# A change to a kernel

A Trainium2 kernel in raw Bass for eight cores. Each change is traced through the code before it is run; then its result is given, and at the end why.

## The inputs

From the reference program:

~~~python
D_MODEL = 2048
BATCH = 4
SEQ = 2048
DEPTH = 1
CHUNK = 64
HG_HEADS = 8
HG_DK = 128
HG_DV = 128
HG_WIDTH = HG_HEADS * HG_DV
AT_HEADS = 16
AT_DH = 64
AT_WIDTH = AT_HEADS * AT_DH
LEFT_CHUNKS = 8
BAND = (LEFT_CHUNKS + 1) * CHUNK
REL_CLIP = 256
N_REL = 2 * REL_CLIP + 1
D_FF = 4 * D_MODEL
N_BRANCH = 2
EPS = 1e-6
D_IN = 4 * HG_WIDTH + 3 * AT_WIDTH + N_BRANCH * D_MODEL
SPLIT_POINTS = (HG_WIDTH, 2 * HG_WIDTH, 3 * HG_WIDTH, 4 * HG_WIDTH,
                4 * HG_WIDTH + AT_WIDTH, 4 * HG_WIDTH + 2 * AT_WIDTH, 4 * HG_WIDTH + 3 * AT_WIDTH)
def setup_inputs(seed: int = 0) -> dict:
    key = jax.random.key(seed)
    ks = jax.random.split(key, 13)
    f32 = jnp.float32
    x = jax.random.normal(ks[0], (BATCH, SEQ, D_MODEL), f32)
    w_in = jax.random.normal(ks[1], (DEPTH, D_MODEL, D_IN), f32) * D_MODEL ** -0.5
    lb_logits = jax.random.normal(ks[2], (DEPTH + 1, HG_WIDTH), f32)
    hg_norm_w = 1.0 + 0.02 * jax.random.normal(ks[3], (DEPTH, HG_DV), f32)
    rel_bias = 0.1 * jax.random.normal(ks[4], (DEPTH, AT_HEADS, N_REL), f32)
    w_branch_a = jax.random.normal(ks[5], (DEPTH, HG_WIDTH, D_MODEL), f32) * HG_WIDTH ** -0.5
    w_branch_b = jax.random.normal(ks[6], (DEPTH, AT_WIDTH, D_MODEL), f32) * AT_WIDTH ** -0.5
    w_out = jax.random.normal(ks[7], (DEPTH, D_MODEL, D_MODEL), f32) * D_MODEL ** -0.5
    norm_mix_w = 1.0 + 0.02 * jax.random.normal(ks[8], (DEPTH, D_MODEL), f32)
    norm_mlp_w = 1.0 + 0.02 * jax.random.normal(ks[9], (DEPTH, D_MODEL), f32)
    w_up = jax.random.normal(ks[10], (DEPTH, D_MODEL, D_FF), f32) * D_MODEL ** -0.5
    w_down = jax.random.normal(ks[11], (DEPTH, D_FF, D_MODEL), f32) * D_FF ** -0.5
    norm_final_w = 1.0 + 0.02 * jax.random.normal(ks[12], (D_MODEL,), f32)
    return {"x": x, "w_in": w_in, "lb_logits": lb_logits, "hg_norm_w": hg_norm_w,
            "rel_bias": rel_bias, "w_branch_a": w_branch_a, "w_branch_b": w_branch_b,
            "w_out": w_out, "norm_mix_w": norm_mix_w, "norm_mlp_w": norm_mlp_w,
            "w_up": w_up, "w_down": w_down, "norm_final_w": norm_final_w}
~~~

## The kernel

This version passes the check below. Parts that the changes do not touch are left out, as marked.

~~~python
from contextlib import ExitStack
import numpy as np
import concourse.bass as bass
import concourse.mybir as mybir
from concourse.bass_utils import run_bass_kernel_spmd
F32 = mybir.dt.float32
BF16 = mybir.dt.bfloat16
AF = mybir.ActivationFunctionType
ALU = mybir.AluOpType
NEG = -30000.0
EPS = 1e-6
QS = 128.0 ** -0.5
SC = 64.0 ** -0.5
SB_LO = 16512
SB_HI = 229344
class Lay:
    def __init__(self, nc):
        self.nc = nc
        self.off = SB_LO
    def room(self, nbytes):
        at = (self.off + 63) // 64 * 64
        self.off = at + nbytes
        assert self.off <= SB_HI, self.off
        return at
# ... lines 25 to 37 left out
def build_nc():
    nc = bass.Bass("TRN2", target_bir_lowering=False)
    def din(name, shape):
        return nc.dram_tensor(name, shape, F32, kind="ExternalInput").ap()
# ... lines 42 to 58 left out
    out_d = nc.dram_tensor("out", [1024, 2048], F32, kind="ExternalOutput").ap()
    L = Lay(nc)
    ident_f = L.put("ident_f", [128], F32)
    ident_b = L.put("ident_b", [128], BF16)
# ... lines 63 to 86 left out
    xn = [L.put("xn_%s" % c, [2048], BF16) for c in "ab"]
# ... lines 88 to 133 left out
    PT = [L.put("PT_%s" % c, [640], BF16) for c in "abc"]
# ... lines 135 to 142 left out
    u2T = uT_own
    wmlp = L.put("wmlp_s", [2048], F32)
    hn = [L.put("hn_%s" % c, [2048], BF16) for c in "ab"]
# ... lines 146 to 148 left out
    rstd5 = L.put("rstd5", [8], F32)
    rr = [L.put("rr_%s" % c, [512], F32) for c in "ab"]
    ssq7 = L.put("ssq7", [8], F32)
    sd7 = L.put("sd7", [8], F32)
    rstd7 = L.put("rstd7", [8], F32)
    slots.append(L.put("wslot_d", [16, 512], BF16, at=H_off))
    hid = [L.put("hid_%s" % c, [4, 1024], BF16, at=H_off + 16384 + 8192 * i) for i, c in enumerate("ab")]
    wrep = L.put("wrep", [2048], F32, at=top3)
    ost = [L.put("ost_%s" % c, [2048], F32, at=H_off + 32768 + 8192 * i) for i, c in enumerate("abcd")]
    U_F, U_HG, U_AT, U_GT, U_OUT, U_MLP, NU = 2, 4, 12, 20, 36, 41, 73
    def slot_of(u):
        if u < 40:
            return u % 3
        if u == 40:
            return 0
        return (2, 1, 3, 0)[(u - U_MLP) % 4]
    w_count = []
    held = [0, 0, 0, 0]
# ... lines 167 to 169 left out
    def t_before(n):
        return 15 * (n // 2) + 8 * (n % 2)
    with ExitStack() as es:
        ps = es.enter_context(nc.psum_tensor("ps", [128, 4096], F32))
        bk = [ps[:, 512 * i:512 * (i + 1)] for i in range(8)]
        def sem(name):
            return es.enter_context(nc.semaphore(name))
        w_in_s = [sem("w_landed_%s" % c) for c in "abcd"]
        c_dma, c_pool, c_dve, c_act = sem("c_dma"), sem("c_pool"), sem("c_dve"), sem("c_act")
        x_in = [sem("x_in_%s" % c) for c in "abcd"]
        wmix_in = sem("wmix_in")
        n_ssq, n_sd, n_rstd, n_xn, n_tp, n_ea, n_ed = [sem("n_" + c) for c in ("ssq", "sd", "rstd", "xn", "tp", "ea", "ed")]
        v_p, v_a, v_d = sem("v_p"), sem("v_a"), sem("v_d")
        hp_f, hp_tr, hp_s = sem("hp_f"), sem("hp_tr"), sem("hp_s")
        ha_th, ha_kt = sem("ha_th"), sem("ha_kt")
        hd_g, hd_P, hd_k, hd_s, hd_one = sem("hd_g"), sem("hd_P"), sem("hd_k"), sem("hd_s"), sem("hd_one")
        (p_q, p_f, p_g, p_tr, p_u, p_A, p_o, p_ms) = [sem("p_" + c) for c in ("q", "f", "g", "tr", "u", "A", "o", "ms")]
        (a_th, a_sq, a_sg, a_lg, a_eb, a_en, a_tok, a_os, a_ln, a_rs) = [
            sem("a_" + c) for c in ("th", "sq", "sg", "lg", "eb", "en", "tok", "os", "ln", "rs")]
        (d_g, d_bb, d_kT, d_qT, d_As, d_T, d_om) = [sem("d_" + c) for c in ("g", "bb", "kT", "qT", "As", "T", "om")]
        l_sb, l_ya = sem("l_sb"), sem("l_ya")
        rbt_in = sem("rbt_in")
        t_qk, t_v, t_s, t_o, t_t = [sem("t_" + c) for c in ("qk", "v", "s", "o", "t")]
        ta_qk, td_qk, ta_v, ta_p, ta_y, td_s, td_r, td_y, td_i, tp_z = [
            sem("t" + c) for c in ("a_qk", "d_qk", "a_v", "a_p", "a_y", "d_s", "d_r", "d_y", "d_i", "p_z")]
        g_p, ga_g, gd_a, gd_b, gd_m = sem("g_p"), sem("ga_g"), sem("gd_a"), sem("gd_b"), sem("gd_m")
        h_in = [sem("h_in_%d" % t) for t in range(8)]
        wmlp_in = sem("wmlp_in")
        o_p, o_d = sem("o_p"), sem("o_d")
        m_ssq, m_sd, m_rstd, m_hn, m_tp, m_ea, m_ed = [sem("m_" + c) for c in ("ssq", "sd", "rstd", "hn", "tp", "ea", "ed")]
        u_p, u_r, u_h, y_p, y_d = sem("u_p"), sem("u_r"), sem("u_h"), sem("y_p"), sem("y_d")
        f_w, f_sq2, f_sd2, f_rs2, f_o = sem("f_w"), sem("f_sq2"), sem("f_sd2"), sem("f_rs2"), sem("f_o")
        out_s = [sem("out_%s" % c) for c in "abcd"]
        def ublk(b):
            if b == 0:
                return uT_h0, 0
            if b == 1:
                return uT_h1, 0
            return uT_own, (b - 2) * 512
        def seg_of(u, s):
            f = slots[slot_of(u)].rearrange("p k c -> p (k c)")
            return [f[:, s * 2048 + k * 128:s * 2048 + (k + 1) * 128] for k in range(16)]
        def chain(e, out, lhs, rhs, done):
            for i in range(len(lhs)):
                ins = e.matmul(out, lhsT=lhs[i], rhs=rhs[i], start=i == 0, stop=i == len(lhs) - 1)
            ins.then_inc(done, 1)
        def sync_program(e):
            def x_tile(i):
                e.dma_start(out=xts[i % 4], in_=xw[i * 128:(i + 1) * 128, :]).then_inc(x_in[i % 4], 16)
            x_tile(0)
            e.dma_start(out=wmix, in_=wmix_d).then_inc(wmix_in, 16)
            for dst, src in ((lbl, lbl_d), (hgw, hgw_d), (crep, crep_d), (hb, hb_d)):
                e.dma_start(out=dst, in_=src).then_inc(c_dma, 16)
            for i in range(1, 16):
                if i >= 4:
                    e.wait_ge(n_xn, i - 3)
                x_tile(i)
            e.wait_ge(p_o, 16)
            e.wait_ge(p_u, 16)
            e.dma_start(out=rbt, in_=rbt_d).then_inc(rbt_in, 16)
            e.wait_ge(t_t, 8)
            e.wait_ge(ta_y, 8)
            e.wait_ge(td_y, 128)
            for t in range(6):
                e.dma_start(out=hres[:, t, :], in_=xw[1024 + t * 128:1152 + t * 128, :]).then_inc(h_in[t], 16)
            e.wait_ge(g_p, 128)
            for t in range(6, 8):
                e.dma_start(out=hres[:, t, :], in_=xw[1024 + t * 128:1152 + t * 128, :]).then_inc(h_in[t], 16)
            e.dma_start(out=wmlp, in_=wmlp_d).then_inc(wmlp_in, 16)
            e.wait_ge(m_hn, 8)
            e.dma_start(out=wrep, in_=wfin_d).then_inc(f_w, 16)
            for t in range(8):
                e.wait_ge(f_o, t + 1)
                e.dma_start(out=out_d[t * 128:(t + 1) * 128, :], in_=ost[t % 4]).then_inc(out_s[t % 4], 16)
            for s in out_s:
                e.wait_ge(s, 32)
        def weight_loads(e, u):
            sl, done = slots[slot_of(u)], w_in_s[slot_of(u)]
            if u < U_AT:
                w, i, n = (w_v, u, 8192) if u < U_F else (w_f, u - U_F, 8192) if u < U_HG else (w_hg, u - U_HG, 6144)
                e.dma_start(out=sl.rearrange("p k c -> p (k c)")[:, 0:n], in_=w[i, :, :]).then_inc(done, 16)
            elif u < U_GT:
                e.dma_start(out=sl.rearrange("p k c -> p (k c)")[:, 0:6144], in_=w_at[u - U_AT, :, :]).then_inc(done, 16)
            elif u < U_OUT:
                e.dma_start(out=sl.rearrange("p k c -> p (k c)")[:, 0:6144], in_=w_gate[u - U_GT, :, :]).then_inc(done, 16)
            elif u < U_MLP:
                e.dma_start(out=sl.rearrange("p k c -> p (k c)"), in_=w_out[(u - U_OUT) % 4, :, :]).then_inc(done, 16)
            else:
                w = w_up if (u - U_MLP) % 2 == 0 else w_down
                e.dma_start(out=sl.rearrange("p k c -> p (k c)"), in_=w[(u - U_MLP) // 2, :, :]).then_inc(done, 16)
        def wait_unit_used(e, u):
            if u < U_F:
                e.wait_ge(v_p, 31 + u)
            elif u < U_HG:
                e.wait_ge(hp_f, 8 * (u - U_F + 1))
            elif u < U_AT:
                e.wait_ge(p_g, 2 * (u - U_HG + 1))
            elif u < U_GT:
                e.wait_ge(t_v, 3 * (u - U_AT + 1))
            elif u < U_OUT:
                e.wait_ge(g_p, 8 * (u - U_GT + 1))
            elif u < U_MLP:
                e.wait_ge(o_p, {36: 4, 37: 28, 38: 24, 39: 20, 40: 32}[u])
            elif (u - U_MLP) % 2 == 0:
                e.wait_ge(u_p, 8 * ((u - U_MLP) // 2 + 1))
            else:
                e.wait_ge(y_p, 8 * ((u - U_MLP) // 2 + 1))
        def pool_program(e):
# ... lines 278 to 283 left out
            e.wait_ge(c_pool, 2)
            e.tensor_copy(ident_b, ident_f).then_inc(c_pool, 1)
            e.memset(eps_c, EPS).then_inc(c_pool, 1)
            e.memset(rmask, 1.0).then_inc(c_pool, 1)
# ... lines 288 to 344 left out
                weight_loads(e, u)
            for u in range(45, NU):
                wait_unit_used(e, u - 4)
                weight_loads(e, u)
        def pool_ya(e, n):
            e.wait_ge(d_om, n + 1)
            e.wait_ge(a_sg, n + 1)
            e.tensor_tensor(out=yaT[:, n // 2, (n % 2) * 512:(n % 2) * 512 + 512], in0=f_om[n % 2], in1=f_sg[n % 3],
                            op=ALU.mult).then_inc(l_ya, 1)
        def pe_transpose(e, i):
            e.wait_ge(n_xn, i + 1)
            for half, drained in ((0, n_ea), (1, n_ed)):
                if i:
                    e.wait_ge(drained, i)
                bt = bk[6 + half].bitcast(BF16)
                for f in range(8):
                    g = 8 * half + f
                    ins = e.transpose(out=bt[:, f * 128:(f + 1) * 128], in_=xn[i % 2][:, g * 128:(g + 1) * 128], identity=ident_b)
                ins.then_inc(n_tp, 1)
        def tile_cols(i):
            uT, t0 = ublk(i // 4)
            return uT, slice(t0 + (i % 4) * 128, t0 + (i % 4) * 128 + 128)
        def pe_values(e, i):
            uT, ts = tile_cols(i)
            e.wait_ge(n_ea, i + 1)
            e.wait_ge(n_ed, i + 1)
            for g in range(2):
                if i == 0:
                    e.wait_ge(w_in_s[slot_of(g)], w_count[g])
                if i >= 3:
                    e.wait_ge(v_d if g else v_a, i - 2)
                chain(e, bk[(2 * i + g) % 6], [uT[:, k, ts] for k in range(16)], [slots[slot_of(g)][:, k, :] for k in range(16)], v_p)
        def pe_norm(e):
            pe_transpose(e, 0)
            for i in range(16):
                if i + 1 < 16:
                    pe_transpose(e, i + 1)
                pe_values(e, i)
        def pe_hist_tr(e, m):
            e.wait_ge(hd_k, m + 1)
            if m >= 2:
                e.wait_ge(ha_kt, m - 1)
            elif m == 1:
                e.wait_ge(n_ea, 16)
            bt = bk[3 + 3 * (m % 2)].bitcast(BF16)
            for j in range(4):
                ins = e.transpose(out=bt[:, j * 128:(j + 1) * 128], in_=h_kh[m % 2][:, j * 128:(j + 1) * 128], identity=ident_b)
            ins.then_inc(hp_tr, 1)
        def pe_hist_s(e, m):
            h, b = m // 2, 1 - m % 2
            e.wait_ge(ha_kt, m + 1)
            if m % 2 == 0 and h >= 2:
                e.wait_ge(hd_s, h - 1)
            for j in range(4):
                ins = e.matmul(bk[4 + h % 2][:, 0:128], lhsT=h_kt[m % 2][:, j, :], rhs=V_hg[:, 4 * b + j, h * 128:(h + 1) * 128],
                               start=m % 2 == 0 and j == 0, stop=m % 2 == 1 and j == 3)
            ins.then_inc(hp_s, 1)
        def pe_hist(e):
            e.wait_ge(v_a, 16)
            e.wait_ge(v_d, 16)
            for m in range(16):
# ... lines 406 to 409 left out
                if m >= 3:
                    e.wait_ge(ha_th, m - 2)
                uT = uT_h1 if b else uT_h0
                chain(e, bk[m % 3], [slots[slot_of(u)][:, k, (h % 4) * 128:(h % 4 + 1) * 128] for k in range(16)],
                      [uT[:, k, :] for k in range(16)], hp_f)
                if m >= 2:
                    pe_hist_tr(e, m - 2)
                if m >= 3:
                    pe_hist_s(e, m - 3)
        def own_proj(e, n, s, b, done, part=(0, 16)):
            h, t0 = n // 2, (n % 2) * 512
            w = seg_of(U_HG + h, s)
            for k in range(*part):
                ins = e.matmul(bk[b], lhsT=w[k], rhs=uT_own[:, k, t0:t0 + 512], start=k == 0, stop=k == 15)
            if part[1] == 16:
                ins.then_inc(done, 1)
        def pe_f(e, n):
            if n % 2 == 0:
                e.wait_ge(w_in_s[slot_of(U_HG + n // 2)], w_count[U_HG + n // 2])
            if n:
                e.wait_ge(a_th, n)
            else:
                e.wait_ge(ha_th, 16)
            own_proj(e, n, 1, 0, p_f)
        def pe_q(e, n, part=(0, 16)):
            if n == 0:
                e.wait_ge(w_in_s[slot_of(U_HG)], w_count[U_HG])
                e.wait_ge(ha_th, 14)
            elif part[0] == 0:
                e.wait_ge(a_sq, n)
            own_proj(e, n, 0, 1, p_q, part)
        def pe_g(e, n):
            if n:
                e.wait_ge(a_sg, n)
            else:
                e.wait_ge(ha_th, 15)
            own_proj(e, n, 2, 2, p_g)
# ... lines 447 to 465 left out
        def pe_u(e, n):
            e.wait_ge(a_tok, n + 1)
            if n:
                e.wait_ge(d_T, t_before(n))
            h, b = n // 2, n % 2
            for c in range(8 - b):
                j, rows = c // 2, slice(c % 2 * 64, c % 2 * 64 + 64)
                ins = e.matmul(bk[5 + c % 2][:, j * 128:(j + 1) * 128], lhsT=b_tok[n % 2][rows, j, :],
                               rhs=V_hg[rows, 8 + 4 * b + j, h * 128:(h + 1) * 128], start=True, stop=True)
            ins.then_inc(p_u, 1)
# ... lines 476 to 488 left out
        def pe_ms(e, n):
            e.wait_ge(a_os, n + 1)
            if n < 15:
                e.wait_ge(d_As, n + 2)
            e.matmul(bk[4], lhsT=ones_b, rhs=b_os, start=True, stop=True).then_inc(p_ms, 1)
# ... lines 494 to 521 left out
        def pe_scores(e, j, n):
            v, qt, hh = 16 * j + n, n // 2, n % 2
            rows = slice(hh * 64, hh * 64 + 64)
            if v >= 3:
                e.wait_ge(ta_p, v - 2)
            for o in range(5):
                kt = qt + 4 - o
                out = bk[2 * (v % 3)][:, o * 128:(o + 1) * 128] if o < 3 else bk[2 * (v % 3) + 1][:, (o - 3) * 128:(o - 2) * 128]
                ins = e.matmul(out, lhsT=akT[rows, kt * 128:(kt + 1) * 128], rhs=aqT[rows, qt * 128:(qt + 1) * 128],
                               start=True, stop=True)
            ins.then_inc(t_s, 1)
# ... lines 533 to 585 left out
        def pe_gates(e):
# ... lines 587 to 589 left out
            for i in range(32):
                m, b, ts = i // 2, 4 * (i % 2), slice((i % 2) * 512, (i % 2) * 512 + 512)
                sl = slots[slot_of(U_GT + m)].rearrange("p k c -> p (k c)")[:, 0:6144].rearrange("p (k c) -> p k c", c=128)
                if i % 2 == 0:
                    e.wait_ge(w_in_s[slot_of(U_GT + m)], w_count[U_GT + m])
                if i >= 2:
                    e.wait_ge(ga_g, 2 * (i - 2) + 1)
                chain(e, bk[b], [sl[:, k, :] for k in range(16)], [uT_own[:, k, ts] for k in range(16)], g_p)
                if i >= 2:
                    e.wait_ge(ga_g, 2 * (i - 2) + 2)
                chain(e, bk[b + 1], [sl[:, 16 + k, :] for k in range(16)], [uT_own[:, k, ts] for k in range(16)], g_p)
                if i >= 2:
                    e.wait_ge(gd_a, i - 1)
                chain(e, bk[b + 2], [sl[:, 32 + k, :] for k in range(8)], [yaT[:, k, ts] for k in range(8)], g_p)
                if i >= 2:
                    e.wait_ge(gd_b, i - 1)
                chain(e, bk[b + 3], [sl[:, 40 + k, :] for k in range(8)], [ybT[:, k, ts] for k in range(8)], g_p)
        def out_group(i):
            if i < 16:
                return i % 4, U_OUT + i // 4
            return 4 + i % 4, (39, 38, 37, 40)[i // 4 - 4]
        def pe_out_group(e, i):
            t, u = out_group(i)
            sl = slots[slot_of(u)]
            if i % 4 == 0:
                e.wait_ge(w_in_s[slot_of(u)], w_count[u])
            if i >= 6:
                e.wait_ge(o_d, i - 5)
            chain(e, bk[i % 6], [mergedT[:, k, t * 128:(t + 1) * 128] for k in range(16)], [sl[:, k, :] for k in range(16)], o_p)
        def pe_hn(e, t):
            e.wait_ge(m_hn, t + 1)
            if t:
                e.wait_ge(m_ea, t)
            for f in range(8):
                ins = e.transpose(out=bk[6].bitcast(BF16)[:, f * 128:(f + 1) * 128], in_=hn[t % 2][:, f * 128:(f + 1) * 128], identity=ident_b)
            ins.then_inc(m_tp, 1)
            if t:
                e.wait_ge(m_ed, t)
            for f in range(8):
                ins = e.transpose(out=bk[7].bitcast(BF16)[:, f * 128:(f + 1) * 128], in_=hn[t % 2][:, (8 + f) * 128:(9 + f) * 128], identity=ident_b)
            ins.then_inc(m_tp, 1)
        def pe_out(e):
            e.wait_ge(gd_m, 32)
            for i in range(32):
                pe_out_group(e, i)
                if i in (19, 21, 23, 25):
                    pe_hn(e, (i - 19) // 2)
        def pe_up(e, fb, un):
            half, fi, i = un // 4, un % 4, 8 * fb + un
            u = U_MLP + 2 * fb
            sl = slots[slot_of(u)]
            if un == 0:
                e.wait_ge(w_in_s[slot_of(u)], w_count[u])
            if i >= 4:
                e.wait_ge(u_r, i - 3)
            elif fb == 0:
                e.wait_ge(o_d, 32)
            if fb == 0 and un in (0, 4):
                e.wait_ge(m_ea, 4 + un)
                e.wait_ge(m_ed, 4 + un)
            chain(e, bk[i % 4], [sl[:, k, fi * 128:(fi + 1) * 128] for k in range(16)],
                  [u2T[:, k, half * 512:(half + 1) * 512] for k in range(16)], u_p)
        def pe_mlp(e):
            for un in range(8):
                pe_up(e, 0, un)
                if un < 4:
                    pe_hn(e, 4 + un)
            for fb in range(16):
                u = U_MLP + 2 * fb + 1
                sb = slots[slot_of(u)].rearrange("p (k g) c -> p k (g c)", g=4)
                e.wait_ge(w_in_s[slot_of(u)], w_count[u])
                for t in range(8):
                    i = 8 * fb + t
                    if t in (0, 4):
                        e.wait_ge(u_h, 8 * fb + 4 + t)
                    if i:
                        e.wait_ge(y_d, i)
                    elif fb == 0:
                        e.wait_ge(m_ea, 8)
                        e.wait_ge(m_ed, 8)
                    for k in range(4):
                        for cg in range(4):
                            ins = e.matmul(bk[4 + cg], lhsT=hid[fb % 2][:, k, t * 128:(t + 1) * 128], rhs=sb[:, k, cg * 512:(cg + 1) * 512],
                                           start=k == 0, stop=k == 3)
                    ins.then_inc(y_p, 1)
                    if fb + 1 < 16:
                        pe_up(e, fb + 1, t)
        def tensor_program(e):
            e.wait_ge(c_pool, 12)
            pe_norm(e)
            pe_hist(e)
            pe_own(e)
            pe_attn(e)
            pe_gates(e)
            pe_out(e)
            pe_mlp(e)
        def act_norm_row(e, i, row, junk, ssq, sd, s_ssq, s_sd):
            e.activation(out=junk, in_=row, func=AF.Square, accum_out=ssq[:, i:i + 1]).then_inc(s_ssq, 1)
            e.wait_ge(s_ssq, i + 1)
            e.activation(out=sd[:, i:i + 1], in_=ssq[:, i:i + 1], func=AF.Sqrt, bias=eps_c[:, 0:1], scale=1.0 / 2048.0).then_inc(s_sd, 1)
        def act_norm(e):
            def row(i):
                e.wait_ge(x_in[i % 4], 16 * (i // 4 + 1))
                act_norm_row(e, i, xts[i % 4], junk0, ssq0, sd0, n_ssq, n_sd)
            def values(i):
                e.wait_ge(v_p, 2 * i + 1)
                e.activation(out=V_hg[:, i, 0:512], in_=bk[(2 * i) % 6], func=AF.Copy).then_inc(v_a, 1)
            row(0)
            row(1)
            for i in range(16):
                uT, ts = tile_cols(i)
                e.wait_ge(n_tp, 2 * i + 1)
                e.activation(out=uT[:, 0:8, ts], in_=bk[6].bitcast(BF16).rearrange("p (a b) -> p a b", b=128), func=AF.Copy).then_inc(n_ea, 1)
                if i + 2 < 16:
                    row(i + 2)
                if i:
                    values(i - 1)
            values(15)
        def act_hist_kt(e, m):
            e.wait_ge(hp_tr, m + 1)
            if m >= 2:
                e.wait_ge(hp_s, m - 1)
            e.activation(out=h_kt[m % 2], in_=bk[3 + 3 * (m % 2)].bitcast(BF16)[:, 0:512].rearrange("p (a b) -> p a b", b=128),
                         func=AF.Copy).then_inc(ha_kt, 1)
        def act_hist(e):
            for m in range(16):
                e.wait_ge(hp_f, m + 1)
                if m >= 2:
                    e.wait_ge(hd_k, m - 1)
                e.activation(out=h_th[m % 2], in_=bk[m % 3], func=AF.Tanh, scale=0.5).then_inc(ha_th, 1)
                if m >= 2:
                    act_hist_kt(e, m - 2)
        def act_th(e, n):
            e.wait_ge(p_f, n + 1)
            if n >= 2:
                e.wait_ge(d_kT, n - 1)
            e.activation(out=f_g[n % 2], in_=bk[0], func=AF.Tanh, scale=0.5).then_inc(a_th, 1)
        def act_silu_q(e, n):
            e.wait_ge(p_q, n + 1)
            if n >= 2:
                e.wait_ge(d_qT, n - 1)
            e.activation(out=f_sq[n % 2], in_=bk[1], func=AF.Silu).then_inc(a_sq, 1)
        def act_silu_g(e, n):
            e.wait_ge(p_g, n + 1)
            if n >= 3:
                e.wait_ge(l_ya, n - 2)
            e.activation(out=f_sg[n % 3], in_=bk[2], func=AF.Silu).then_inc(a_sg, 1)
        def act_ln(e, n):
            e.wait_ge(d_g, n + 1)
            if n:
                e.wait_ge(d_bb, n)
            e.activation(out=f_lg, in_=f_g[n % 2], func=AF.Ln).then_inc(a_lg, 1)
        def act_exps(e, n):
            e.wait_ge(d_bb, n + 1)
            if n >= 3:
                e.wait_ge(d_T, t_before(n - 2) + 1)
                e.wait_ge(l_sb, 3 * (n - 2) + 1)
                e.wait_ge(d_qT, n - 2)
            e.activation(out=f_eb[n % 3], in_=f_bb, func=AF.Exp).then_inc(a_eb, 1)
            if n:
                e.wait_ge(d_kT, n)
            e.activation(out=f_en, in_=f_bb, func=AF.Exp, scale=-1.0).then_inc(a_en, 1)
        def act_tok(e, n):
            e.wait_ge(p_tr, n + 1)
            if n >= 2:
                e.wait_ge(p_u, n - 1)
            e.activation(out=b_tok[n % 2], in_=bk[3].bitcast(BF16)[:, 0:512].rearrange("p (a b) -> p a b", b=128),
                         func=AF.Copy).then_inc(a_tok, 1)
        def act_square(e, n):
            e.wait_ge(p_o, n + 1)
            if n:
                e.wait_ge(p_ms, n)
            e.activation(out=b_os, in_=bk[7], func=AF.Square).then_inc(a_os, 1)
        def act_ms(e, n):
            e.wait_ge(p_ms, n + 1)
            if n:
                e.wait_ge(d_om, n)
            e.activation(out=f_os, in_=bk[4], func=AF.Ln, bias=eps_c[:, 0:1]).then_inc(a_ln, 1)
            e.wait_ge(a_ln, n + 1)
            e.activation(out=f_os, in_=f_os, func=AF.Exp, scale=-0.5).then_inc(a_rs, 1)
        def act_own(e):
            act_silu_q(e, 0)
# ... lines 772 to 793 left out
        def act_probs(e, j, n):
# ... lines 795 to 813 left out
            if hist[3] == hist[4]:
                bias = (cbh if hist[3] else crep)[:, head:head + 1]
                e.activation(out=PT[u][:, 384:640], in_=far[:, 0:256], func=AF.Exp, bias=bias, scale=SC).then_inc(ta_p, 1)
            else:
                e.activation(out=PT[u][:, 384:512], in_=far[:, 0:128], func=AF.Exp, bias=(cbh if hist[3] else crep)[:, head:head + 1], scale=SC)
                e.activation(out=PT[u][:, 512:640], in_=far[:, 128:256], func=AF.Exp,
                             bias=(cbh if hist[4] else crep)[:, head:head + 1], scale=SC).then_inc(ta_p, 1)
        def act_attn(e):
            bt = bk[6].bitcast(BF16)
            e.wait_ge(td_i, 4)
            for j in range(8):
                for i in (0, 2, 4):
# ... lines 826 to 828 left out
                    dst = aqT[:, 0:512] if i == 0 else akT[:, (i - 2) * 512:(i - 1) * 512]
                    e.activation(out=dst, in_=bk[6], func=AF.Copy).then_inc(ta_qk, 1)
                for wg in range(3):
                    e.wait_ge(t_v, 3 * j + wg + 1)
                    if j:
                        e.wait_ge(t_o, 16 * j)
                    e.activation(out=Vext[:, wg * 4:(wg + 1) * 4, :, 0:64],
                                 in_=bk[6 + (5 + wg) % 2].rearrange("p (a b c) -> p a b c", b=2, c=64), func=AF.Copy).then_inc(ta_v, 1)
                for n in range(16):
                    act_probs(e, j, n)
                e.wait_ge(t_t, j + 1)
                e.activation(out=ybT[:, j, :], in_=bt, func=AF.Copy).then_inc(ta_y, 1)
        def act_gates(e):
            for i in range(32):
                b = 4 * (i % 2)
                if i >= 2:
                    e.wait_ge(gd_m, i - 1)
                e.wait_ge(g_p, 4 * i + 1)
                e.activation(out=g_a[i % 2], in_=bk[b], func=AF.Sigmoid).then_inc(ga_g, 1)
                e.wait_ge(g_p, 4 * i + 2)
                e.activation(out=g_b[i % 2], in_=bk[b + 1], func=AF.Sigmoid).then_inc(ga_g, 1)
        def act_hn(e, t):
            e.wait_ge(o_d, 13 + t if t < 4 else 25 + t)
            act_norm_row(e, t, hres[:, t, :], junk5, ssq5, sd5, m_ssq, m_sd)
        def act_hn_out(e, t):
            e.wait_ge(m_tp, 2 * t + 1)
            e.activation(out=u2T[:, 0:8, t * 128:(t + 1) * 128], in_=bk[6].bitcast(BF16).rearrange("p (a b) -> p a b", b=128),
                         func=AF.Copy).then_inc(m_ea, 1)
        def act_up(e, i):
            e.wait_ge(u_p, i + 1)
            if i >= 2:
                e.wait_ge(u_h, i - 1)
            e.activation(out=rr[i % 2], in_=bk[i % 4], func=AF.Relu).then_inc(u_r, 1)
        def scalar_program(e):
            e.wait_ge(c_dve, 1)
            e.activation(out=lbw[:, 8:16], in_=lbw[:, 0:8], func=AF.Exp, scale=-1.0).then_inc(c_act, 1)
            e.wait_ge(c_act, 1)
            e.activation(out=lbw[:, 0:8], in_=lbw[:, 0:8], func=AF.Exp).then_inc(c_act, 1)
            e.wait_ge(c_pool, 12)
            act_norm(e)
            act_hist(e)
            act_own(e)
            act_attn(e)
            e.wait_ge(td_y, 128)
            act_gates(e)
            e.wait_ge(g_p, 128)
            for t in range(4):
                act_hn(e, t)
                if t:
                    act_hn_out(e, t - 1)
            act_hn_out(e, 3)
            act_hn(e, 4)
            act_hn(e, 5)
            act_hn(e, 6)
            act_up(e, 0)
            act_hn_out(e, 4)
            act_hn(e, 7)
            for i in range(1, 4):
                act_up(e, i)
                act_hn_out(e, 4 + i)
            for i in range(4, 128):
                act_up(e, i)
            for t in range(8):
                e.wait_ge(y_d, 121 + t)
                act_norm_row(e, t, hres[:, t, :], junk5, ssq7, sd7, f_sq2, f_sd2)
        def dve_norm(e):
            def row(i):
                e.wait_ge(n_sd, i + 1)
                e.reciprocal(rstd0[:, i:i + 1], sd0[:, i:i + 1]).then_inc(n_rstd, 1)
                e.wait_ge(n_rstd, i + 1)
                if i >= 2:
                    e.wait_ge(n_tp, 2 * (i - 1))
                e.scalar_tensor_tensor(out=xn[i % 2], in0=xts[i % 4], scalar=rstd0[:, i:i + 1], in1=wmix, op0=ALU.mult,
                                       op1=ALU.mult).then_inc(n_xn, 1)
            def values(i):
                e.wait_ge(v_p, 2 * i + 2)
                e.tensor_copy(V_hg[:, i, 512:1024], bk[(2 * i + 1) % 6]).then_inc(v_d, 1)
            e.wait_ge(wmix_in, 16)
            row(0)
            row(1)
            for i in range(16):
                uT, ts = tile_cols(i)
                e.wait_ge(n_tp, 2 * i + 2)
                e.tensor_copy(uT[:, 8:16, ts], bk[7].bitcast(BF16).rearrange("p (a b) -> p a b", b=128)).then_inc(n_ed, 1)
                if i + 2 < 16:
                    row(i + 2)
                if i:
                    values(i - 1)
            values(15)
        def dve_hist_s(e, h):
            e.wait_ge(hp_s, 2 * h + 2)
            e.tensor_scalar(out=S0[:, h, :], in0=bk[4 + h % 2][:, 0:128], scalar1=-1.0, scalar2=None, op0=ALU.mult).then_inc(hd_s, 1)
        def dve_hist(e):
            e.memset(h_P[:, 1024:1025], 1.0).then_inc(hd_one, 1)
            e.wait_ge(hd_one, 1)
            for m in range(16):
                h, b = m // 2, 1 - m % 2
                t0, th = b * 512, h_th[m % 2]
                e.wait_ge(ha_th, m + 1)
                e.tensor_scalar(out=th, in0=th, scalar1=hom[:, h:h + 1], scalar2=lbm[:, h:h + 1], op0=ALU.mult, op1=ALU.add).then_inc(hd_g, 1)
                e.wait_ge(hd_g, m + 1)
                if m:
                    e.wait_ge(hd_P, m)
                e.tensor_tensor_scan(out=h_P[:, t0:t0 + 512][:, ::-1], data0=th[:, ::-1], data1=zeros.broadcast_to([128, 512]),
                                     initial=h_P[:, t0 + 512:t0 + 513], op0=ALU.mult, op1=ALU.add).then_inc(hd_P, 1)
                e.wait_ge(hd_P, m + 1)
                if m >= 2:
                    e.wait_ge(hp_tr, m - 1)
                e.scalar_tensor_tensor(out=h_kh[m % 2], in0=th, scalar=1.0, in1=h_P[:, t0 + 1:t0 + 513], op0=ALU.subtract,
                                       op1=ALU.mult).then_inc(hd_k, 1)
                if m >= 5 and m % 2 == 1:
                    dve_hist_s(e, (m - 5) // 2)
        def dve_g(e, n):
            h = n // 2
            e.wait_ge(a_th, n + 1)
            e.tensor_scalar(out=f_g[n % 2], in0=f_g[n % 2], scalar1=hom[:, h:h + 1], scalar2=lbm[:, h:h + 1], op0=ALU.mult,
                            op1=ALU.add).then_inc(d_g, 1)
        def dve_scan(e, n):
            e.wait_ge(a_lg, n + 1)
            if n:
                e.wait_ge(a_en, n)
            e.tensor_tensor_scan(out=f_bb, data0=rmask, data1=f_lg, initial=0.0, op0=ALU.mult, op1=ALU.add).then_inc(d_bb, 1)
        def dve_kq(e, n):
            e.wait_ge(a_en, n + 1)
            e.wait_ge(d_g, n + 1)
            if n >= 2:
                e.wait_ge(p_A, n - 1)
                e.wait_ge(p_tr, n - 1)
            e.scalar_tensor_tensor(out=b_kT[n % 2], in0=f_g[n % 2], scalar=1.0, in1=f_en, op0=ALU.subtract, op1=ALU.mult).then_inc(d_kT, 1)
            e.wait_ge(a_sq, n + 1)
            e.wait_ge(a_eb, n + 1)
            if n >= 2:
                e.wait_ge(p_o, n - 1)
            e.scalar_tensor_tensor(out=b_qT[n % 2], in0=f_sq[n % 2], scalar=QS, in1=f_eb[n % 3], op0=ALU.mult, op1=ALU.mult).then_inc(d_qT, 1)
        def dve_As(e, n):
            e.wait_ge(p_A, n + 1)
            if n >= 2:
                e.wait_ge(p_o, n - 1)
            e.tensor_tensor(out=b_As[n % 2], in0=bk[4], in1=maskA, op=ALU.mult).then_inc(d_As, 1)
# ... lines 968 to 983 left out
        def dve_om(e, n):
            e.wait_ge(a_rs, n + 1)
            if n >= 2:
                e.wait_ge(l_ya, n - 1)
            e.scalar_tensor_tensor(out=f_om[n % 2], in0=bk[7], scalar=hgw[:, 0:1], in1=f_os, op0=ALU.mult, op1=ALU.mult).then_inc(d_om, 1)
# ... lines 989 to 1006 left out
        def dve_scores(e, j, n):
            v, hh = 16 * j + n, n % 2
            e.wait_ge(t_s, v + 1)
            if v >= 3:
                e.wait_ge(ta_p, v - 2)
            e.scalar_tensor_tensor(out=tmpS[v % 3], in0=bk[2 * (v % 3)][:, 0:384], scalar=SC, in1=rbt[:, 2 * j + hh, :], op0=ALU.mult,
                                   op1=ALU.add).then_inc(td_s, 1)
# ... lines 1014 to 1058 left out
        def dve_down(e, i):
            t = i % 8
            e.wait_ge(y_p, i + 1)
            if i >= 8:
                e.wait_ge(y_d, i - 7)
            e.tensor_tensor(out=hres[:, t, :], in0=hres[:, t, :], in1=ps[:, 2048:4096], op=ALU.add).then_inc(y_d, 1)
        def dve_square(e, i):
            fb, un = i // 8, i % 8
            half, fi = un // 4, un % 4
            e.wait_ge(u_r, i + 1)
            if fb >= 2:
                e.wait_ge(y_p, 8 * (fb - 1))
            elif i == 0:
                e.wait_ge(o_p, 32)
            e.tensor_tensor(out=hid[fb % 2][:, fi, half * 512:(half + 1) * 512], in0=rr[i % 2], in1=rr[i % 2], op=ALU.mult).then_inc(u_h, 1)
        def dve_out_add(e, i):
            t, u = out_group(i)
            cg = (u - U_OUT) % 4
            e.wait_ge(o_p, i + 1)
            if i in (0, 1, 2, 3, 16, 17, 18, 19):
                e.wait_ge(h_in[t], 16)
            else:
                e.wait_ge(o_d, i - 3)
            hv = hres[:, t, cg * 512:(cg + 1) * 512]
            e.tensor_tensor(out=hv, in0=hv, in1=bk[i % 6], op=ALU.add).then_inc(o_d, 1)
        def dve_hn(e, t):
            if t == 0:
                e.wait_ge(wmlp_in, 16)
            e.wait_ge(m_sd, t + 1)
            e.reciprocal(rstd5[:, t:t + 1], sd5[:, t:t + 1]).then_inc(m_rstd, 1)
            e.wait_ge(m_rstd, t + 1)
            if t >= 2:
                e.wait_ge(m_tp, 2 * (t - 1))
            e.scalar_tensor_tensor(out=hn[t % 2], in0=hres[:, t, :], scalar=rstd5[:, t:t + 1], in1=wmlp, op0=ALU.mult,
                                   op1=ALU.mult).then_inc(m_hn, 1)
        def dve_hn_out(e, t):
            e.wait_ge(m_tp, 2 * t + 2)
            e.tensor_copy(u2T[:, 8:16, t * 128:(t + 1) * 128], bk[7].bitcast(BF16).rearrange("p (a b) -> p a b", b=128)).then_inc(m_ed, 1)
        def dve_final(e, t):
            e.wait_ge(f_sd2, t + 1)
            e.reciprocal(rstd7[:, t:t + 1], sd7[:, t:t + 1]).then_inc(f_rs2, 1)
            e.wait_ge(f_rs2, t + 1)
            if t >= 4:
                e.wait_ge(out_s[t % 4], 16)
            e.scalar_tensor_tensor(out=ost[t % 4], in0=hres[:, t, :], scalar=rstd7[:, t:t + 1], in1=wrep, op0=ALU.mult,
                                   op1=ALU.mult).then_inc(f_o, 1)
        def vector_program(e):
# ... lines 1106 to 1119 left out
            dve_hist(e)
            dve_own(e)
            dve_attn(e)
            e.wait_ge(ta_p, 128)
            dve_gates(e)
            for i in range(32):
                dve_out_add(e, i)
                if i in (17, 19, 21, 23):
                    dve_hn(e, (i - 17) // 2)
                if i in (20, 22, 24, 26):
                    dve_hn_out(e, (i - 20) // 2)
            dve_hn(e, 4)
            dve_hn(e, 5)
            dve_square(e, 0)
            dve_hn_out(e, 4)
            dve_hn(e, 6)
            dve_square(e, 1)
            dve_hn_out(e, 5)
            dve_hn(e, 7)
            dve_square(e, 2)
            dve_hn_out(e, 6)
            dve_square(e, 3)
            dve_hn_out(e, 7)
            for i in range(4, 8):
                dve_square(e, i)
            for i in range(120):
                dve_down(e, i)
                dve_square(e, i + 8)
            e.wait_ge(u_p, 128)
            e.wait_ge(f_w, 16)
            for t in range(8):
                dve_down(e, 120 + t)
# ... lines 1152 to 1154 left out
        with nc.Block() as block:
            @block.sync
            def _(e):
                sync_program(e)
            @block.tensor
            def _(e):
                tensor_program(e)
            @block.scalar
            def _(e):
                scalar_program(e)
            @block.vector
            def _(e):
                vector_program(e)
            @block.gpsimd
            def _(e):
                pool_program(e)
    return nc
def _host_prep(inputs):
    x = np.asarray(inputs["x"], dtype=np.float32)
# ... lines 1174 to 1189 left out
    def tiles(w, cols):
        w = np.asarray(w, np.float32)
        kt, nb = w.shape[0] // 128, w.shape[1] // cols
        return w.reshape(kt, 128, nb, cols).transpose(2, 1, 0, 3)
# ... lines 1194 to 1210 left out
        b, half = c // 2, c % 2
# ... lines 1212 to 1221 left out
_NC_CACHE = {}
def kernel(**inputs):
    in_maps = _host_prep(inputs)
    if "nc" not in _NC_CACHE:
        _NC_CACHE["nc"] = build_nc()
    nc = _NC_CACHE["nc"]
    res = run_bass_kernel_spmd(nc, in_maps, core_ids=list(range(8)))
    out = np.zeros((4, 2048, 2048), np.float32)
    for c in range(8):
        b, half = c // 2, c % 2
        out[b, half * 1024:(half + 1) * 1024] = res.results[c]["out"]
    return out
~~~

## The check

Each version is built for the chip and then run in the instruction-level simulator with its race detector on. The run must end, and the outputs must be finite and agree with the reference within bounds. A version can fail by a data race, a semaphore race, a deadlock, NaN or inf, wrong values, a read of memory that it has not written, or a refusal by the build. The simulator fills memory that was never written with NaN and refuses most reads of bytes that still belong to an earlier tile.

## Change 1, to the kernel above

~~~diff
--- before.py
+++ after.py
@@ -178,7 +178,7 @@
         c_dma, c_pool, c_dve, c_act = sem("c_dma"), sem("c_pool"), sem("c_dve"), sem("c_act")
         x_in = [sem("x_in_%s" % c) for c in "abcd"]
         wmix_in = sem("wmix_in")
-        n_ssq, n_sd, n_rstd, n_xn, n_tp, n_ea, n_ed = [sem("n_" + c) for c in ("ssq", "sd", "rstd", "xn", "tp", "ea", "ed")]
+        n_ssq, n_sd, n_rstd, n_xn, n_t = [sem("n_" + c) for c in ("ssq", "sd", "rstd", "xn", "t")]
         v_p, v_a, v_d = sem("v_p"), sem("v_a"), sem("v_d")
         hp_f, hp_tr, hp_s = sem("hp_f"), sem("hp_tr"), sem("hp_s")
         ha_th, ha_kt = sem("ha_th"), sem("ha_kt")
@@ -196,7 +196,7 @@
         h_in = [sem("h_in_%d" % t) for t in range(8)]
         wmlp_in = sem("wmlp_in")
         o_p, o_d = sem("o_p"), sem("o_d")
-        m_ssq, m_sd, m_rstd, m_hn, m_tp, m_ea, m_ed = [sem("m_" + c) for c in ("ssq", "sd", "rstd", "hn", "tp", "ea", "ed")]
+        m_ssq, m_sd, m_rstd, m_hn, m_t = [sem("m_" + c) for c in ("ssq", "sd", "rstd", "hn", "t")]
         u_p, u_r, u_h, y_p, y_d = sem("u_p"), sem("u_r"), sem("u_h"), sem("y_p"), sem("y_d")
         f_w, f_sq2, f_sd2, f_rs2, f_o = sem("f_w"), sem("f_sq2"), sem("f_sd2"), sem("f_rs2"), sem("f_o")
         out_s = [sem("out_%s" % c) for c in "abcd"]
@@ -209,6 +209,9 @@
         def seg_of(u, s):
             f = slots[slot_of(u)].rearrange("p k c -> p (k c)")
             return [f[:, s * 2048 + k * 128:s * 2048 + (k + 1) * 128] for k in range(16)]
+        def tile_cols(i):
+            uT, t0 = ublk(i // 4)
+            return uT, slice(t0 + (i % 4) * 128, t0 + (i % 4) * 128 + 128)
         def chain(e, out, lhs, rhs, done):
             for i in range(len(lhs)):
                 ins = e.matmul(out, lhsT=lhs[i], rhs=rhs[i], start=i == 0, stop=i == len(lhs) - 1)
@@ -220,10 +223,14 @@
             e.dma_start(out=wmix, in_=wmix_d).then_inc(wmix_in, 16)
             for dst, src in ((lbl, lbl_d), (hgw, hgw_d), (crep, crep_d), (hb, hb_d)):
                 e.dma_start(out=dst, in_=src).then_inc(c_dma, 16)
-            for i in range(1, 16):
-                if i >= 4:
-                    e.wait_ge(n_xn, i - 3)
+            for i in range(1, 4):
                 x_tile(i)
+            for i in range(16):
+                uT, ts = tile_cols(i)
+                e.wait_ge(n_xn, i + 1)
+                e.dma_start_transpose(out=uT[:, :, ts], in_=xn[i % 2]).then_inc(n_t, 16)
+                if i + 4 < 16:
+                    x_tile(i + 4)
             e.wait_ge(p_o, 16)
             e.wait_ge(p_u, 16)
             e.dma_start(out=rbt, in_=rbt_d).then_inc(rbt_in, 16)
@@ -236,7 +243,9 @@
             for t in range(6, 8):
                 e.dma_start(out=hres[:, t, :], in_=xw[1024 + t * 128:1152 + t * 128, :]).then_inc(h_in[t], 16)
             e.dma_start(out=wmlp, in_=wmlp_d).then_inc(wmlp_in, 16)
-            e.wait_ge(m_hn, 8)
+            for t in range(8):
+                e.wait_ge(m_hn, t + 1)
+                e.dma_start_transpose(out=u2T[:, :, t * 128:(t + 1) * 128], in_=hn[t % 2]).then_inc(m_t, 16)
             e.dma_start(out=wrep, in_=wfin_d).then_inc(f_w, 16)
             for t in range(8):
                 e.wait_ge(f_o, t + 1)
@@ -351,23 +360,9 @@
             e.wait_ge(a_sg, n + 1)
             e.tensor_tensor(out=yaT[:, n // 2, (n % 2) * 512:(n % 2) * 512 + 512], in0=f_om[n % 2], in1=f_sg[n % 3],
                             op=ALU.mult).then_inc(l_ya, 1)
-        def pe_transpose(e, i):
-            e.wait_ge(n_xn, i + 1)
-            for half, drained in ((0, n_ea), (1, n_ed)):
-                if i:
-                    e.wait_ge(drained, i)
-                bt = bk[6 + half].bitcast(BF16)
-                for f in range(8):
-                    g = 8 * half + f
-                    ins = e.transpose(out=bt[:, f * 128:(f + 1) * 128], in_=xn[i % 2][:, g * 128:(g + 1) * 128], identity=ident_b)
-                ins.then_inc(n_tp, 1)
-        def tile_cols(i):
-            uT, t0 = ublk(i // 4)
-            return uT, slice(t0 + (i % 4) * 128, t0 + (i % 4) * 128 + 128)
         def pe_values(e, i):
             uT, ts = tile_cols(i)
-            e.wait_ge(n_ea, i + 1)
-            e.wait_ge(n_ed, i + 1)
+            e.wait_ge(n_t, 16 * (i + 1))
             for g in range(2):
                 if i == 0:
                     e.wait_ge(w_in_s[slot_of(g)], w_count[g])
@@ -375,17 +370,12 @@
                     e.wait_ge(v_d if g else v_a, i - 2)
                 chain(e, bk[(2 * i + g) % 6], [uT[:, k, ts] for k in range(16)], [slots[slot_of(g)][:, k, :] for k in range(16)], v_p)
         def pe_norm(e):
-            pe_transpose(e, 0)
             for i in range(16):
-                if i + 1 < 16:
-                    pe_transpose(e, i + 1)
                 pe_values(e, i)
         def pe_hist_tr(e, m):
             e.wait_ge(hd_k, m + 1)
             if m >= 2:
                 e.wait_ge(ha_kt, m - 1)
-            elif m == 1:
-                e.wait_ge(n_ea, 16)
             bt = bk[3 + 3 * (m % 2)].bitcast(BF16)
             for j in range(4):
                 ins = e.transpose(out=bt[:, j * 128:(j + 1) * 128], in_=h_kh[m % 2][:, j * 128:(j + 1) * 128], identity=ident_b)
@@ -616,24 +606,10 @@
             if i >= 6:
                 e.wait_ge(o_d, i - 5)
             chain(e, bk[i % 6], [mergedT[:, k, t * 128:(t + 1) * 128] for k in range(16)], [sl[:, k, :] for k in range(16)], o_p)
-        def pe_hn(e, t):
-            e.wait_ge(m_hn, t + 1)
-            if t:
-                e.wait_ge(m_ea, t)
-            for f in range(8):
-                ins = e.transpose(out=bk[6].bitcast(BF16)[:, f * 128:(f + 1) * 128], in_=hn[t % 2][:, f * 128:(f + 1) * 128], identity=ident_b)
-            ins.then_inc(m_tp, 1)
-            if t:
-                e.wait_ge(m_ed, t)
-            for f in range(8):
-                ins = e.transpose(out=bk[7].bitcast(BF16)[:, f * 128:(f + 1) * 128], in_=hn[t % 2][:, (8 + f) * 128:(9 + f) * 128], identity=ident_b)
-            ins.then_inc(m_tp, 1)
         def pe_out(e):
             e.wait_ge(gd_m, 32)
             for i in range(32):
                 pe_out_group(e, i)
-                if i in (19, 21, 23, 25):
-                    pe_hn(e, (i - 19) // 2)
         def pe_up(e, fb, un):
             half, fi, i = un // 4, un % 4, 8 * fb + un
             u = U_MLP + 2 * fb
@@ -645,15 +621,12 @@
             elif fb == 0:
                 e.wait_ge(o_d, 32)
             if fb == 0 and un in (0, 4):
-                e.wait_ge(m_ea, 4 + un)
-                e.wait_ge(m_ed, 4 + un)
+                e.wait_ge(m_t, 16 * (4 + un))
             chain(e, bk[i % 4], [sl[:, k, fi * 128:(fi + 1) * 128] for k in range(16)],
                   [u2T[:, k, half * 512:(half + 1) * 512] for k in range(16)], u_p)
         def pe_mlp(e):
             for un in range(8):
                 pe_up(e, 0, un)
-                if un < 4:
-                    pe_hn(e, 4 + un)
             for fb in range(16):
                 u = U_MLP + 2 * fb + 1
                 sb = slots[slot_of(u)].rearrange("p (k g) c -> p k (g c)", g=4)
@@ -664,9 +637,6 @@
                         e.wait_ge(u_h, 8 * fb + 4 + t)
                     if i:
                         e.wait_ge(y_d, i)
-                    elif fb == 0:
-                        e.wait_ge(m_ea, 8)
-                        e.wait_ge(m_ed, 8)
                     for k in range(4):
                         for cg in range(4):
                             ins = e.matmul(bk[4 + cg], lhsT=hid[fb % 2][:, k, t * 128:(t + 1) * 128], rhs=sb[:, k, cg * 512:(cg + 1) * 512],
@@ -697,9 +667,6 @@
             row(0)
             row(1)
             for i in range(16):
-                uT, ts = tile_cols(i)
-                e.wait_ge(n_tp, 2 * i + 1)
-                e.activation(out=uT[:, 0:8, ts], in_=bk[6].bitcast(BF16).rearrange("p (a b) -> p a b", b=128), func=AF.Copy).then_inc(n_ea, 1)
                 if i + 2 < 16:
                     row(i + 2)
                 if i:
@@ -850,10 +817,6 @@
         def act_hn(e, t):
             e.wait_ge(o_d, 13 + t if t < 4 else 25 + t)
             act_norm_row(e, t, hres[:, t, :], junk5, ssq5, sd5, m_ssq, m_sd)
-        def act_hn_out(e, t):
-            e.wait_ge(m_tp, 2 * t + 1)
-            e.activation(out=u2T[:, 0:8, t * 128:(t + 1) * 128], in_=bk[6].bitcast(BF16).rearrange("p (a b) -> p a b", b=128),
-                         func=AF.Copy).then_inc(m_ea, 1)
         def act_up(e, i):
             e.wait_ge(u_p, i + 1)
             if i >= 2:
@@ -874,18 +837,13 @@
             e.wait_ge(g_p, 128)
             for t in range(4):
                 act_hn(e, t)
-                if t:
-                    act_hn_out(e, t - 1)
-            act_hn_out(e, 3)
             act_hn(e, 4)
             act_hn(e, 5)
             act_hn(e, 6)
             act_up(e, 0)
-            act_hn_out(e, 4)
             act_hn(e, 7)
             for i in range(1, 4):
                 act_up(e, i)
-                act_hn_out(e, 4 + i)
             for i in range(4, 128):
                 act_up(e, i)
             for t in range(8):
@@ -897,7 +855,7 @@
                 e.reciprocal(rstd0[:, i:i + 1], sd0[:, i:i + 1]).then_inc(n_rstd, 1)
                 e.wait_ge(n_rstd, i + 1)
                 if i >= 2:
-                    e.wait_ge(n_tp, 2 * (i - 1))
+                    e.wait_ge(n_t, 16 * (i - 1))
                 e.scalar_tensor_tensor(out=xn[i % 2], in0=xts[i % 4], scalar=rstd0[:, i:i + 1], in1=wmix, op0=ALU.mult,
                                        op1=ALU.mult).then_inc(n_xn, 1)
             def values(i):
@@ -907,9 +865,6 @@
             row(0)
             row(1)
             for i in range(16):
-                uT, ts = tile_cols(i)
-                e.wait_ge(n_tp, 2 * i + 2)
-                e.tensor_copy(uT[:, 8:16, ts], bk[7].bitcast(BF16).rearrange("p (a b) -> p a b", b=128)).then_inc(n_ed, 1)
                 if i + 2 < 16:
                     row(i + 2)
                 if i:
@@ -1088,12 +1043,9 @@
             e.reciprocal(rstd5[:, t:t + 1], sd5[:, t:t + 1]).then_inc(m_rstd, 1)
             e.wait_ge(m_rstd, t + 1)
             if t >= 2:
-                e.wait_ge(m_tp, 2 * (t - 1))
+                e.wait_ge(m_t, 16 * (t - 1))
             e.scalar_tensor_tensor(out=hn[t % 2], in0=hres[:, t, :], scalar=rstd5[:, t:t + 1], in1=wmlp, op0=ALU.mult,
                                    op1=ALU.mult).then_inc(m_hn, 1)
-        def dve_hn_out(e, t):
-            e.wait_ge(m_tp, 2 * t + 2)
-            e.tensor_copy(u2T[:, 8:16, t * 128:(t + 1) * 128], bk[7].bitcast(BF16).rearrange("p (a b) -> p a b", b=128)).then_inc(m_ed, 1)
         def dve_final(e, t):
             e.wait_ge(f_sd2, t + 1)
             e.reciprocal(rstd7[:, t:t + 1], sd7[:, t:t + 1]).then_inc(f_rs2, 1)
@@ -1126,20 +1078,14 @@
                 dve_out_add(e, i)
                 if i in (17, 19, 21, 23):
                     dve_hn(e, (i - 17) // 2)
-                if i in (20, 22, 24, 26):
-                    dve_hn_out(e, (i - 20) // 2)
             dve_hn(e, 4)
             dve_hn(e, 5)
             dve_square(e, 0)
-            dve_hn_out(e, 4)
             dve_hn(e, 6)
             dve_square(e, 1)
-            dve_hn_out(e, 5)
             dve_hn(e, 7)
             dve_square(e, 2)
-            dve_hn_out(e, 6)
             dve_square(e, 3)
-            dve_hn_out(e, 7)
             for i in range(4, 8):
                 dve_square(e, i)
             for i in range(120):
~~~

### Trace

1. Hunks in order.
 - Semaphores `n_tp, n_ea, n_ed` become one `n_t`; `m_tp, m_ea, m_ed` become one `m_t`.
 - `tile_cols` moves above `chain`, text unchanged.
 - `sync_program`: x tiles 1..3 load at once; then, for i in 0..15, wait `n_xn`, DMA-transpose `xn[i % 2]` into `uT[:, :, ts]` with `n_t` +16, and load tile i+4.
 - `sync_program`, MLP: eight transposes of `hn[t % 2]` into `u2T`, `m_t` +16 each, before the `wrep` load.
 - PE: `pe_transpose`, `pe_hn` and the bank 6/7 waits go; `pe_values` waits `n_t` 16(i+1); `pe_up` waits `m_t` 64 and 128.
 - ACT and DVE: drains of banks 6 and 7 go; `row(i)` waits `n_t` 16(i-1); `dve_hn(t)` waits `m_t` 16(t-1).

2. Operands of the new DMA. `xn` is [128, 2048] BF16 and the destination slice is [128, 16, 128] in SBUF. The Trainium skill's DMA page requires a 2-byte dtype, an SBUF destination, a partition count that is a multiple of 16, 32-byte alignment and an SP or ACT queue. The slice starts are multiples of 256 bytes, `room` aligns tensors to 64, and the queue is SP. Element (p, k, c) should be xn[c, 128k+p], the layout the removed code produced. How the builder's transpose call treats a 3-D output is not printed; nothing shown forbids it.

3. Can two transposing streams corrupt each other? All new transposes come from SP. The printed Pool loads are plain copies to weight slots. Only one stream transposes, so that hazard does not arise here.

4. x tiles and their slots. Tile 4 is issued after `n_xn` 1, tile 15 after `n_xn` 12; the former rule `wait_ge(n_xn, i - 3)` gives the same numbers. Slot i%4 is free when `scalar_tensor_tensor` of row i-4 is done. ACT's Square on that tile precedes it through `n_ssq`, `n_sd`, `n_rstd`. Each `x_in` semaphore has one load in flight at a time. This closes.

5. How many norm transposes are in flight? DVE runs `row(0)` and `row(1)` with no `n_t` wait, since the guard is `if i >= 2`. So `n_xn` can reach 2 while transpose 0 still runs.
 - SP i=0: `wait_ge(n_xn, 1)`, issue T0, issue x_tile(4).
 - SP i=1: `wait_ge(n_xn, 2)`, issue T1. Nothing here waits for `n_t` 16.
 - T0 and T1 both add 16 to `n_t`.
 In a middle trip, row(8) waits `n_t` 112, meant as T0..T6 complete. T7 may still be in flight when row 8 raises `n_xn` to 9, and SP then issues T8. T7 and T8 overlap. At the end, row(15) waits 224 (T0..T13), so T14 and T15 overlap.

6. What do the waits on `n_t` then mean? `pe_values(0)` waits `n_t` 16, wanting T0. While T0 and T1 are outstanding, the count can be made of parts of both. The skill's DMA page says that up to 16 engines finish independently, each posting +1, and that two DMAs in flight sharing a semaphore let a wait pass before the earlier one has landed; it asks for one semaphore per in-flight slot. Same-queue issue gives no cover: completion is not FIFO per issuing engine.
 - With, say, 10 increments from T0 and 6 from T1, PE reads `uT_h0[:, k, 0:128]` before all of T0 has landed.
 - DVE `row(2)` waits `n_t` 16 too, and overwrites `xn_a` that T0 reads.
 Is there another line that orders T1 behind T0? The only SP wait between them is `n_xn` 2, raised by row(1), which itself waits for `n_sd`, `n_rstd` and not for `n_t`. No line closes it: different increments can meet this wait.

7. Does the kernel elsewhere avoid this? `x_in` is four semaphores, `h_in` eight, `out_s` four, weights one per slot, each with a single outstanding load per partial wait. `c_dma` is shared by four loads, but its waiter is in left-out lines. The new `n_t` breaks the pattern those printed waits keep.

8. MLP side. `dve_hn(0)` and `dve_hn(1)` have no `m_t` wait, so transposes 0 and 1 can overlap. `dve_hn(2)` waits `m_t` 16, with both possible. `pe_up(0, 0)` waits 64 for tiles 0..3, while `dve_hn(4)` needs only 48; transposes 3 and 4 can be in flight together, and the 64 can mix them. The final wait of 128 (un=4) counts all eight and is unambiguous, as is `n_t` 256 at i=15. The same fault stands at the partial counts.

9. Does removing the drains break the PSUM banks? `pe_hist_tr(1)` used `n_ea` 16 to free bank 6; no norm access to banks 6 or 7 remains, as the values use banks (2i+g)%6. In the MLP, y chains use banks 4..7; out groups use 0..5 and `pe_up(0, 0)` waits `o_d` 32. That closes the banks.

10. Does `u2T = uT_own` still have readers when it is rewritten? Gate chains read `uT_own`, and SP passed `wait_ge(g_p, 128)` earlier in its own program. Closed. Norm's `values(15)` on ACT and DVE wait `v_p` 31 and 32, which PE reaches after `n_t` 256, so later overlays of `xn` stay ordered after all transposes.

11. Deadlock? T0 needs only row 0; row 2 needs T0. At the MLP, tiles 0..3 reach `m_hn` 4 at out group 23. `pe_up(0, 0)` then proceeds; `act_up(0)` precedes `act_hn(7)`, and `dve_hn(7)` follows `dve_square(1)`, which needs `u_p` 2 only. `pe_up(0, 4)` needs `m_t` 128 after `dve_hn(7)`. No cycle appears. `wrep` still follows `m_hn` 8. Left-out parts of `pool_program` and `vector_program` are not judged.

12. Weighing. Layout, banks and progress close. The first fault met is the partial wait on `n_t` at 16, with T0 and T1 unordered; the associated early reads of `uT` are its consequence and come second as a classification. `m_t` repeats it later. The remaining doubt is whether the detector treats same-queue transposes as ordered. The forecast is a semaphore race at the norm.

Verdict before the run: it fails with a semaphore race (chance of passing: 10 in 100).

### Result

The version failed with a semaphore race.

~~~text
SemaphoreRace: DVE (I-15497) waits for semaphore $117 n_t >= 16, which can be met by SP (I-168) (incremented it to 16) and also by SP (I-171) (incremented it to 32): on hardware the wait may pass after either.
~~~

## Trying a fix

Steps 5 and 6 found it: DVE's `n_t` >= 16 belongs to `row(2)`, I-168 is transpose 0 and I-171 transpose 1. Step 8 names the twin on `m_t`. SP must await the preceding transpose before issuing the next, which makes every partial count exact at both places.

~~~diff
--- before.py
+++ after.py
@@ -229,4 +229,6 @@
                 uT, ts = tile_cols(i)
                 e.wait_ge(n_xn, i + 1)
+                if i:
+                    e.wait_ge(n_t, 16 * i)
                 e.dma_start_transpose(out=uT[:, :, ts], in_=xn[i % 2]).then_inc(n_t, 16)
                 if i + 4 < 16:
@@ -246,4 +248,6 @@
             for t in range(8):
                 e.wait_ge(m_hn, t + 1)
+                if t:
+                    e.wait_ge(m_t, 16 * t)
                 e.dma_start_transpose(out=u2T[:, :, t * 128:(t + 1) * 128], in_=hn[t % 2]).then_inc(m_t, 16)
             e.dma_start(out=wrep, in_=wfin_d).then_inc(f_w, 16)
~~~

Transpose i now starts only after `n_t` or `m_t` holds 16 for each earlier one, so each count has one source and the next increments follow it. The new waits need only transposes already issued, so no cycle arises. The main risk is a hidden second fault: the 3-D transpose layout giving wrong values, or an overlay in left-out lines that had relied on a removed drain. Chance of passing: 73 in 100.

The patched version passed the check.

The pass confirms that ordering neighbouring transposes ends the semaphore race; the patched version was not run on a chip. The try's "SP must await the preceding transpose" is too strict: one semaphore for each of the two buffers, with every wait on its own buffer's count, would also do. The patch cures the fault with more order than two buffers need: it gives up the overlap of neighbouring transposes, and `x_tile(i + 4)` for i >= 1 now also waits for transpose i-1. The wait on `m_t` mends step 8's place, though no run tested that hunk alone. The printed code shows no further place.

## Why change 1 failed

The deciding rule is on the Trainium skill's DMA page: a DMA's 16 counts come from engines that finish independently, so two DMAs in flight on one semaphore can satisfy a wait before the earlier has landed.

A chip could be harmed (not run): `row(2)` could overwrite `xn[0]` under transpose 0, and `pe_values(0)` could read `uT_h0` early. The original kernel used `n_tp`, `n_ea` and `n_ed`, raised by in-order engines' own instructions.

The trace in hindsight. Step 6 decided it, built on step 5's two unguarded rows. The result settles step 12's doubt: same-queue transposes count as unordered for the wait.

Step 11 is false in "needs `u_p` 2 only": `dve_square(1)` waits `u_r` 2, and `act_up(1)` comes after `act_hn(7)`, which waits `o_d` 32. No cycle follows, so its conclusion stands.

Step 8's second fault, on `m_t`, was not reported; the patched version does not have it, because SP waits `m_t` 16t before it issues transpose t, which is 64 before transpose 4. The pass settles step 2's doubts about the 3-D destination: the build accepts it, and the values agree with the reference in the simulator. Steps 3 and 7 rest partly on left-out Pool loads.

To carry over. When engine copies signalled by +1 become DMAs signalled by +16, check for each partial wait whether a later DMA on that semaphore can be issued before the wanted one completes; two alternating buffers in flight can use one semaphore each, or a wait that keeps one DMA in flight.
